# A change to a kernel

A Trainium2 kernel in Tile. Each change is traced through the code before it is run; then its result is given, and at the end why.

## The inputs

From the reference program:

~~~python
D_MODEL = 2048
BATCH = 1
SEQ = 256
DEPTH = 1
HEAD_DIM = 128
NSA_HEADS = 8
NSA_KV_HEADS = 2
CMP_LEN = 32
CMP_STRIDE = 16
CMP_HIDDEN = 2 * HEAD_DIM
SEL_BLOCK = 64
SEL_TOP_N = 16
NSA_WINDOW = 512
NSA_Q_CHUNK = 64
SWA_HEADS = 8
SWA_KV_HEADS = 2
SWA_WINDOW = 128
MOBA_HEADS = 8
MOBA_KV_HEADS = 2
MOBA_BLOCK = 256
MOBA_TOP_K = 3
MOBA_Q_CHUNK = 16
BAND_BLOCK = 128
N_BUCKETS = 32
BUCKET_MAX_DIST = 128
TOTAL_HEADS = NSA_HEADS + SWA_HEADS + MOBA_HEADS
N_BRANCHES = 3
MIX_WIDTH = NSA_HEADS * HEAD_DIM
D_FF = 4 * D_MODEL
RMS_EPS = 1e-6
NEG_INF = -1e30
FORCE_SCORE = 1e30
TINY = 1e-30
SPLIT_POINTS = tuple(int(v) for v in np.cumsum(SPLIT_SIZES)[:-1])
D_IN = sum(SPLIT_SIZES)
MEM_LEN = 256
EPS = 1e-6
POOL_WINDOWS = (2, 4, 8, 16)
POOL_GROUP_DIM = D_MODEL // 8
POOL_DIM = POOL_GROUP_DIM * len(POOL_WINDOWS)
HGRN_DK = 128
HGRN_DV = 128
HGRN_HEADS = D_MODEL // 256
HGRN_DIM = HGRN_HEADS * HGRN_DK
MIX_DIM = POOL_DIM + HGRN_DIM
IN_DIM = POOL_DIM + 4 * HGRN_DIM
def setup_inputs(seed=0):
    out = dict(first_inputs(seed))
    for name, value in second_inputs(seed + 1).items():
        if name != "x":
            out[name + "_2"] = value
    return out
def setup_inputs(seed=0):
    import zlib
    import numpy as np
    out = dict(_drawn_inputs(seed))
    spreads = {}
    factors = {'cmp_pos': 2.849,
     'swa_sinks': 8.0,
     'norm_mix': 7.232,
     'pool_scale_2': 3.863,
     'hgrn_norm_2': 8.0,
     'norm_xattn_2': 6.613,
     'norm_mem_2': 4.675,
     'norm_final_2': 7.973,
     'norm_mlp': 3.277,
     'norm_ffn_2': 8.0}
    for name, (base, spread) in spreads.items():
        noise = np.random.default_rng([zlib.crc32(name.encode()), seed]).standard_normal(out[name].shape)
        drawn = base * np.exp(spread * noise) if base else spread * noise
        out[name] = jnp.asarray(drawn.astype(out[name].dtype))
    for name, factor in factors.items():
        out[name] = (out[name] * factor).astype(out[name].dtype)
    return out
~~~

## The kernel

This version passes the check below.

~~~python
import math
from contextlib import ExitStack
import numpy as np
import concourse.bass as bass
import concourse.tile as tile
from concourse import mybir
F32 = mybir.dt.float32
F32R = mybir.dt.float32r
I32 = mybir.dt.int32
U8 = mybir.dt.uint8
AF = mybir.ActivationFunctionType
ALU = mybir.AluOpType
AX = mybir.AxisListType
PSUM = bass.MemoryType.PSUM
DRAM = bass.MemoryType.DRAM
D = 2048
S = 256
P = 128
HD = 128
KK = 2
CB = 512
EPS = 1e-6
TINY = 1e-30
NEG = -1e30
N_LEVELS = 8
def _blocks(w, cols=None):
    w = np.asarray(w)
    k, n = w.shape
    w = w.reshape(k // (P * KK), KK, P, n // CB, CB)
    return np.ascontiguousarray(w.transpose(3, 0, 2, 1, 4))
def _col(v):
    v = np.asarray(v).reshape(-1)
    return np.ascontiguousarray(v.reshape(-1, P).T)
def _nat(x):
    return np.ascontiguousarray(np.asarray(x).reshape(2, P, -1).transpose(1, 0, 2))
def _trans(x):
    x = np.asarray(x).reshape(S, -1).T
    return np.ascontiguousarray(x.reshape(-1, P, S).transpose(1, 0, 2))
def _bucket(dist):
    n = np.maximum(dist, 0)
    ratio = np.log(np.maximum(n, 1).astype(np.float32) / np.float32(16)) / np.float32(math.log(8.0))
    large = np.minimum(16 + (ratio * np.float32(16)).astype(np.int32), 31)
    return np.where(n < 16, n, large)
def _constants():
    f = np.float32
    c = {}
    m = np.arange(512)
    dist = m - 255
    c["c_onehot"] = (_bucket(dist)[None, :] == np.arange(32)[:, None]).astype(f)
    row = np.zeros((24, 512), f)
    row[:, dist < 0] = NEG
    row[8:16, dist >= 128] = NEG
    c["c_maskrow"] = row
    t = np.arange(S)
    ok = (t[:, None] - (np.arange(15) * 16 + 31)[None, :] >= 0).astype(f)
    c["c_cmpmask"] = np.ascontiguousarray(ok.reshape(2, P, 15).transpose(1, 0, 2))
    hm = np.zeros((P, 8), f)
    hm[np.arange(P), np.arange(P) // 16] = 0.5
    c["c_headmask"] = hm
    c["c_ident"] = np.eye(P, dtype=f)
    s = np.arange(P)
    lm = np.zeros((N_LEVELS + 1, P, P), f)
    msk = np.zeros((N_LEVELS, P, P), f)
    lm[0] = s[:, None] > s[None, :]
    lm[N_LEVELS] = s[:, None] <= s[None, :]
    msk[0] = np.eye(P)
    for lv in range(1, N_LEVELS):
        w = P >> lv
        ref = (s // (2 * w)) * (2 * w) + w - 1
        up = (s // w) % 2 == 1
        a = (s[:, None] > ref[None, :]) & (s[:, None] <= s[None, :])
        b = (s[:, None] > s[None, :]) & (s[:, None] <= ref[None, :])
        lm[lv] = np.where(up[None, :], a, b)
        same = (s[:, None] // (2 * w)) == (s[None, :] // (2 * w))
        msk[lv] = same & (~up)[:, None] & up[None, :]
    lm = np.concatenate([lm[:N_LEVELS], lm[N_LEVELS:], lm[1:4]])
    c["c_levels"] = np.ascontiguousarray(lm.transpose(1, 0, 2))
    c["c_levelmask"] = np.ascontiguousarray(msk.transpose(1, 0, 2))
    band = np.zeros((4, S, S), f)
    for g, w in enumerate((2, 4, 8, 16)):
        d = t[None, :] - t[:, None]
        cnt = np.minimum(t + 1, w).astype(f)
        band[g] = ((d >= 0) & (d < w)).astype(f) / cnt[None, :] - (d == 0).astype(f)
    c["c_band"] = np.ascontiguousarray(band.reshape(4, 2, P, S).transpose(2, 1, 0, 3))
    c["c_before"] = (s[:, None] < s[None, :]).astype(f)
    c["c_iota"] = np.ascontiguousarray(np.broadcast_to(np.arange(S, dtype=f)[None, :], (P, S)))
    c["c_down4"] = np.ascontiguousarray(np.broadcast_to(np.array([4, 3, 2, 1], f)[None, :], (P, 4)))
    return c
def _prepare(i):
    g = {k: np.asarray(v) for k, v in i.items()}
    a = {}
    a["x_nat"] = _nat(g["x"])
    a["x_tr"] = _trans(g["x"])
    a["mem_nat"] = _nat(g["mem_2"])
    a["mem_tr"] = _trans(g["mem_2"])
    for n in ("norm_mix", "norm_mlp", "norm_mix_2", "norm_xattn_2", "norm_mem_2", "pool_scale_2"):
        a[n] = _col(g[n])
    a["norm_ffn_col"] = _col(g["norm_ffn_2"])
    for n in ("norm_final", "norm_ffn_2", "norm_final_2"):
        a[n + "_row"] = g[n].reshape(1, D)
    a["hgrn_norm_2"] = g["hgrn_norm_2"].reshape(1, P)
    a["hgrn_lb"] = g["hgrn_lb_logits_2"]
    a["sinks"] = g["swa_sinks"].reshape(1, 8)
    a["rel_bias"] = g["rel_bias"]
    a["pos_tr"] = np.ascontiguousarray(g["cmp_pos"][0].transpose(2, 0, 1))
    w1 = g["cmp_w1"][0].reshape(2, 8, 4, P, 256)
    a["cmp_w1"] = np.ascontiguousarray(w1.transpose(0, 1, 3, 2, 4))
    a["cmp_w2"] = np.ascontiguousarray(g["cmp_w2"][0].reshape(2, 2, P, P).transpose(2, 0, 1, 3))
    w = g["w_in"][0]
    o = np.cumsum([0, 1024, 256, 256, 256, 256, 256, 256, 24, 1024, 256, 256, 1024, 256, 256, 6144])
    (aq, akc, avc, aks, avs, akw, avw, ag, bq, bk, bv, cq, ck, cv, mg) = [
        w[:, o[j]:o[j + 1]] for j in range(15)]
    a["w_in"] = _blocks(np.concatenate([aks, akw, aq, akc, avc, avs, avw, bk, bv, bq, ck, cv, cq, mg], axis=1))
    a["w_agate"] = np.ascontiguousarray(ag.reshape(16, P, 24).transpose(1, 0, 2))
    a["w_branch"] = np.stack([_blocks(g["w_branch"][0, m]) for m in range(3)])
    a["w_out"] = _blocks(g["w_out"][0])
    a["w_mlp_in"] = _blocks(g["w_mlp_in"][0])
    a["w_mlp_out"] = np.stack([_blocks(g["w_mlp_out"][0][c * D:(c + 1) * D]) for c in range(4)])
    w = g["w_in_2"][0]
    u, q, f, iv, gg = [w[:, j * 1024:(j + 1) * 1024] for j in range(5)]
    a["w_in_2"] = _blocks(np.concatenate([q, f, iv, gg, u], axis=1))
    a["pool_w"] = np.ascontiguousarray(g["pool_w_2"][0].reshape(4, 2, P, 256).transpose(2, 0, 1, 3))
    a["w_out_2"] = _blocks(g["w_out_2"][0])
    for n in "qkvo":
        a["xw" + n] = _blocks(g["xattn_w" + n + "_2"][0])
    r = np.concatenate([g["router_group_2"][0], g["router_expert_2"][0]], axis=1)
    a["router"] = np.ascontiguousarray(r.reshape(16, P, 20).transpose(1, 0, 2))
    a["w_gate"] = np.stack([_blocks(g["w_gate_2"][0, e])[0] for e in range(16)])
    a["w_up"] = np.stack([_blocks(g["w_up_2"][0, e])[0] for e in range(16)])
    a["w_down"] = np.stack([_blocks(g["w_down_2"][0, e]) for e in range(16)])
    a.update(_constants())
    return a
class Operand:
    def __init__(self, alloc, kt, name, n=S):
        self.per = 1024 // n
        self.hi = [alloc([self.per, n], F32R, name + "h") for _ in range(kt // self.per)]
        self.lo = [alloc([self.per, n], F32R, name + "l") for _ in range(kt // self.per)]
    def at(self, k, ts):
        g, j = divmod(k, self.per)
        return self.hi[g][:, j, ts], self.lo[g][:, j, ts]
    def group(self, k0, n, ts):
        g, j = divmod(k0, self.per)
        return self.hi[g][:, j:j + n, ts], self.lo[g][:, j:j + n, ts]
def tile_model(ctx, tc, A, out, dbg=None, upto=99):
    nc = tc.nc
    sb = ctx.enter_context(tc.tile_pool(name="sb", bufs=1))
    ps = ctx.enter_context(tc.tile_pool(name="ps", bufs=1, space=PSUM))
    dr = ctx.enter_context(tc.tile_pool(name="dr", bufs=1, space=DRAM))
    V, SC, G, T = nc.vector, nc.scalar, nc.gpsimd, nc.tensor
    N_RAW, N_HI, N_LO, N_S4, N_S2 = 6, 4, 4, 26, 6
    N_L = 6
    N_GATHER = 4
    def s4(shape, dt=F32, name="s4"):
        return sb.tile([P] + shape, dt, tag="S4", bufs=N_S4, name=name)
    def s2(shape, dt=F32, name="s2"):
        assert int(np.prod(shape)) <= 512
        return sb.tile([P] + shape, dt, tag="S2", bufs=N_S2, name=name)
    def own(tag, bufs, shape, dt=F32):
        return sb.tile([P] + shape, dt, tag=tag, bufs=bufs, name=tag)
    def s1(shape, dt=F32, name="s1"):
        assert int(np.prod(shape)) <= 256
        return sb.tile([P] + shape, dt, tag="S1", bufs=4, name=name)
    def tiny(shape, dt=F32, name="tn", bufs=16):
        assert int(np.prod(shape)) <= 8
        return sb.tile([P] + shape, dt, tag="tiny", bufs=bufs, name=name)
    def keep(shape, name, dt=F32, p=P):
        return sb.tile([p] + shape, dt, tag="k_" + name, name=name)
    def const(name, eng=None, dt=F32):
        a = A[name]
        t = sb.tile(list(a.shape), dt, tag="k_" + name, name=name)
        (eng or nc.gpsimd).dma_start(t, a)
        return t
    def acc(name="acc"):
        return ps.tile([P, CB], F32, tag="acc", bufs=4, name=name)
    def misc(name="ms", dt=F32):
        return ps.tile([P, CB], dt, tag="ms", bufs=3, name=name)
    def turn(name="tr"):
        return ps.tile([P, CB], F32, tag="tr", bufs=1, name=name)
    def bc(ap, n):
        return ap.unsqueeze(len(ap.shape)).to_broadcast(list(ap.shape) + [n])
    def row_all(name, off, n):
        a = A[name]
        return bass.AP(tensor=a.tensor, offset=a.offset + off, ap=[[0, P], [1, n]])
    def dump(name, ap):
        if dbg is not None and name in dbg:
            nc.sync.dma_start(dbg[name], ap)
    def wtile(src, shape, eng=None):
        raw = sb.tile([P] + shape, F32, tag="raw", bufs=N_RAW, name="raw")
        (eng or nc.sync).dma_start(raw, src)
        hi = sb.tile([P] + shape, F32R, tag="whi", bufs=N_HI, name="whi")
        SC.copy(hi, raw)
        lo = sb.tile([P] + shape, F32R, tag="wlo", bufs=N_LO, name="wlo")
        V.tensor_sub(lo, raw, hi.bitcast(F32))
        return hi, lo
    def mm3(o, x, wh, wl, first, last):
        xh, xl = x
        T.matmul(o, xh, wh, start=first, stop=False)
        T.matmul(o, xh, wl, start=False, stop=False)
        T.matmul(o, xl, wh, start=False, stop=last)
    TS = [slice(0, P), slice(P, 2 * P)]
    def dense_block(x, kt, src):
        p = [acc(), acc()]
        for kq in range(kt // KK):
            wh, wl = wtile(src[kq], [KK, CB])
            for k in range(KK):
                kk = kq * KK + k
                for t in range(2):
                    mm3(p[t], x.at(kk, TS[t]), wh[:, k], wl[:, k], kk == 0, kk == kt - 1)
        return p
    def split(dst, src, scale=None):
        h, l = dst
        if scale is None:
            SC.copy(h, src)
            V.tensor_sub(l, src, h.bitcast(F32))
        else:
            SC.mul(h, src, scale)
            V.scalar_tensor_tensor(l, src, scale, h.bitcast(F32), op0=ALU.mult, op1=ALU.subtract)
    def transposed(nat, n=4, mk=None):
        p = (mk or turn)("tp")
        for j in range(n):
            T.transpose(p[:, j * P:(j + 1) * P], nat[:, j * P:(j + 1) * P], ident)
        return p[:, :n * P].rearrange("p (j t) -> p j t", j=n)
    def operand(kt, name):
        return Operand(s4, kt, name)
    def norm_operand(dst, k0, t, nat, gain):
        p = transposed(nat)
        y = s2([4, P], name="gx")
        V.tensor_mul(y, p, bc(gain[:, k0:k0 + 4], P))
        split(dst.group(k0, 4, TS[t]), y)
    def sumsq(ss, t, j, src):
        sq = s2([CB], name="sq")
        SC.activation(sq, src, AF.Square, accum_out=ss[:, t, j:j + 1])
    def rstd_of(ss, n, name, m=2):
        v = keep([m], "rsv" + name)
        V.tensor_reduce(v, ss, op=ALU.add, axis=AX.X)
        return rstd_from(v, n, name, m)
    def rstd_from(v, n, name, m=2):
        r = keep([m], "rsr" + name)
        q = keep([m], "rsq" + name)
        V.tensor_scalar(v, v, 1.0 / n, EPS, op0=ALU.mult, op1=ALU.add)
        G.tensor_tensor(r, v, mhalf[:, 0:1].to_broadcast([P, m]), op=ALU.pow)
        V.tensor_mul(q, r, r)
        V.tensor_mul(q, q, v)
        V.tensor_scalar(q, q, -0.5, 1.5, op0=ALU.mult, op1=ALU.add)
        V.tensor_mul(r, r, q)
        return r
    def times(r, c, name):
        y = keep([r.shape[1]], name)
        V.tensor_scalar(y, r, c, None, op0=ALU.mult)
        return y
    gain1 = const("norm_mix", nc.sync)
    ident = const("c_ident")
    mhalf = keep([1], "mhalf")
    V.memset(mhalf, -0.5)
    h1 = operand(16, "h1")
    for c in range(4):
        cs = slice(4 * c, 4 * c + 4)
        xt = s4([4, S], name="xt")
        nc.sync.dma_start(xt, A["x_tr"][:, cs])
        V.tensor_mul(xt, xt, bc(gain1[:, cs], S))
        split(h1.group(4 * c, 4, slice(0, S)), xt)
    def gated(tiles, after):
        for tl in tiles:
            flat = tl.rearrange("p a b -> p (a b)") if len(tl.shape) == 3 else tl
            V.tensor_copy(flat[:, 0:1], after)
    def load_nat(name, eng, after=None):
        ts = []
        for nb in range(4):
            x = s4([2, CB], name="xn")
            if after is not None:
                gated([x], after)
            eng.dma_start(x, A[name][:, :, nb * CB:(nb + 1) * CB])
            ts.append(x)
        return ts
    def stats(tiles, name):
        ss = keep([2, 4], "ss" + name)
        for nb in range(4):
            for t in range(2):
                sumsq(ss, t, nb, tiles[nb][:, t])
        return rstd_of(ss, D, name)
    r1 = stats(load_nat("x_nat", nc.gpsimd), "n1")
    rq = times(r1, HD ** -0.5, "rq")
    rh = times(r1, 0.5, "rh")
    relb = const("rel_bias")
    oneh, mrow, brow = [s2([CB], name="b%d" % j) for j in range(3)]
    nc.gpsimd.dma_start(oneh[:32], A["c_onehot"])
    nc.gpsimd.dma_start(mrow[:24], A["c_maskrow"])
    pb = misc("pb")
    T.matmul(pb[:24, :], relb, oneh[:32], start=True, stop=True)
    V.tensor_add(brow[:24], pb[:24, :], mrow[:24])
    bdr = dr.tile([24, CB], F32, name="bdr")
    nc.gpsimd.dma_start(bdr, brow[:24])
    def bias_tile(h0, nh=4, j0=0, n=S, after=None):
        b = s4([nh, n], name="bias")
        if after is not None:
            gated([b], after)
        src = bass.AP(tensor=bdr.tensor, offset=bdr.offset + h0 * CB + 384 - j0 - n, ap=[[1, P], [CB, nh], [1, n]])
        nc.gpsimd.dma_start(b, src)
        return b
    def backward(b, h0, nh, c, n, step=1):
        base = b[:, h0, c:c + 1]
        return bass.AP(tensor=base.tensor, offset=base.offset,
                       ap=[list(base.ap[0]), [b.shape[2], nh], [-step, n]])
    def evac_nat(p, scale, mk=None):
        y = own("nat", 3, [CB])
        SC.mul(y, p, scale)
        return y
    def block_T(p, dst, j0, scale):
        for t in range(2):
            tp = transposed(evac_nat(p[t], scale[:, t:t + 1]))
            V.tensor_copy(dst[:, j0:j0 + 4, TS[t]], tp)
    def evac_block(p, scale, name):
        y = s4([2, CB], name=name)
        for t in range(2):
            SC.mul(y[:, t], p[t], scale[:, t:t + 1])
        return y
    W = A["w_in"]
    akT = s4([4, S], name="akT")
    block_T(dense_block(h1, 16, W[0]), akT, 0, r1)
    def q_blocks(w, name):
        qs = []
        for j in range(2):
            q = s4([4, S], name=name)
            block_T(dense_block(h1, 16, w[j]), q, 0, rq)
            qs.append(q)
        return qs
    aqT = q_blocks(W[1:3], "aqT")
    acT = s4([4, S], name="acT")
    block_T(dense_block(h1, 16, W[3]), acT, 0, r1)
    av = evac_block(dense_block(h1, 16, W[4]), r1, "av")
    wag = s2([16, 24], name="wag")
    nc.gpsimd.dma_start(wag, A["w_agate"])
    wagh = s2([16, 24], F32R, name="wagh")
    wagl = s2([16, 24], F32R, name="wagl")
    split((wagh, wagl), wag)
    agate = keep([2, 24], "agate")
    for t in range(2):
        p = misc("pag")
        for k in range(16):
            mm3(p[:, :24], h1.at(k, TS[t]), wagh[:, k], wagl[:, k], k == 0, k == 15)
        SC.activation(agate[:, t], p[:, :24], AF.Tanh, scale=rh[:, t:t + 1])
    V.tensor_scalar(agate, agate, 0.5, 0.5, op0=ALU.mult, op1=ALU.add)
    posT = const("pos_tr")
    w2 = s2([2, 2, P], name="cmp_w2")
    nc.gpsimd.dma_start(w2, A["cmp_w2"])
    hm = const("c_headmask")
    cmask = const("c_cmpmask")
    kcm = keep([2, 15], "kcm")
    Vz = s4([8, P], name="Vz")
    for ty in range(2):
        kp = s4([32, 30], name="kp")
        for h in range(2):
            base = acT[:, 2 * ty + h, 0:1]
            src = bass.AP(tensor=base.tensor, offset=base.offset, ap=[list(base.ap[0]), [1, 32], [16, 15]])
            V.tensor_add(kp[:, :, h * 15:(h + 1) * 15], src, bc(posT[:, ty, :], 15))
        st = []
        for half in range(2):
            s = s4([16, 64], F32R, name="cst")
            ls = slice(16 * half, 16 * half + 16)
            V.memset(s[:, :, 30:32].bitcast(F32), 0.0)
            SC.copy(s[:, :, 0:30], kp[:, ls])
            V.tensor_sub(s[:, :, 32:62], kp[:, ls], s[:, :, 0:30].bitcast(F32))
            st.append(s)
        pc = acc("pc")
        for lq in range(8):
            wh, wl = wtile(A["cmp_w1"][ty, lq], [4, 256])
            for l in range(4):
                ll = lq * 4 + l
                s = st[ll // 16][:, ll % 16, 0:62]
                T.matmul(pc[:62, :256], s, wh[:, l], start=ll == 0, stop=False)
                T.matmul(pc[:62, :256], s, wl[:, l], start=False, stop=ll == 31)
        z0, z1, z2 = [s2([256], name="z%d" % j) for j in range(3)]
        SC.copy(z0[:30], pc[32:62, :256])
        V.tensor_add(z0[:30], pc[:30, :256], z0[:30])
        V.tensor_mul(z1[:30], z0[:30], z0[:30])
        V.tensor_scalar(z1[:30], z1[:30], 0.044715, 1.0, op0=ALU.mult, op1=ALU.add)
        V.tensor_mul(z1[:30], z1[:30], z0[:30])
        SC.activation(z2[:30], z1[:30], AF.Tanh, scale=math.sqrt(2.0 / math.pi))
        V.scalar_tensor_tensor(z1[:30], z2[:30], 1.0, z0[:30], op0=ALU.add, op1=ALU.mult)
        pt = misc("pt")
        for k in range(2):
            T.transpose(pt[:, k * 32:k * 32 + 30], z1[:30, k * P:(k + 1) * P], ident[:30, :30])
        zT = s2([2, 30], name="zT")
        V.tensor_copy(zT, pt[:, 0:64].rearrange("p (k c) -> p k c", k=2)[:, :, :30])
        po = misc("po")
        if ty == 0:
            for k in range(2):
                T.matmul(po[:, :30], w2[:, 0, k], zT[:, k], start=k == 0, stop=k == 1)
            V.tensor_scalar(kcm.rearrange("p a b -> p (a b)"), po[:, :30], 0.5, None, op0=ALU.mult)
        else:
            ze = s2([2, 8, 16], name="ze")
            V.memset(ze, 0.0)
            for k in range(2):
                for kv in range(2):
                    src = zT[:, k, kv * 15:(kv + 1) * 15].unsqueeze(1).to_broadcast([P, 4, 15])
                    V.tensor_copy(ze[:, k, kv * 4:(kv + 1) * 4, 0:15], src)
            for k in range(2):
                T.matmul(po[:, :P], ze[:, k].rearrange("p a b -> p (a b)"), w2[:, 1, k], start=k == 0, stop=k == 1)
            V.tensor_mul(Vz, po[:, :P].unsqueeze(1).to_broadcast([P, 8, P]), bc(hm, P))
    def probs(qT, h0, kT, bias, t, gate=None, sink=None):
        nh = 4 if t == 0 else 2
        nk = P * (t + 1)
        Ps = []
        for b in range(4 // nh):
            hl = b * nh
            hh = h0 + hl
            sp = misc("sp")
            sv = sp.rearrange("p (h k) -> p h k", h=nh)
            for j in range(nh):
                T.matmul(sv[:, j], qT[:, hl + j, TS[t]], kT[:, :nk], start=True, stop=True)
            L = own("L", N_L, [nh, nk])
            V.tensor_add(L, sv, backward(bias, hl, nh, nk - 1, nk))
            nm = tiny([nh], name="nm")
            V.tensor_reduce(nm, L, op=ALU.max, axis=AX.X, negate=True)
            if sink is not None:
                V.tensor_tensor(nm, nm, sink[0][:, hh:hh + nh], op=ALU.min)
            sm = tiny([nh], name="sm")
            for j in range(nh):
                SC.activation(L[:, j], L[:, j], AF.Exp, bias=nm[:, j:j + 1], accum_out=sm[:, j:j + 1])
            if sink is not None:
                e = tiny([nh], name="es")
                V.tensor_add(e, sink[1][:, hh:hh + nh], nm)
                SC.activation(e, e, AF.Exp)
                V.tensor_add(sm, sm, e)
            V.tensor_scalar(sm, sm, TINY, None, op0=ALU.max)
            V.reciprocal(sm, sm)
            if gate is not None:
                V.tensor_mul(sm, sm, gate[:, hh:hh + nh])
            V.tensor_mul(L, L, bc(sm, nk))
            Ps.append(L)
        pt = s4([t + 1, CB], name="PT")
        for kb in range(t + 1):
            tp = misc("tp")
            for j in range(4):
                T.transpose(tp[:, j * P:(j + 1) * P], Ps[j // nh][:, j % nh, kb * P:(kb + 1) * P], ident)
            SC.copy(pt[:, kb], tp)
        return pt
    def pv(o, pt, v, t, first, last):
        for kb in range(t + 1):
            T.matmul(o, v[:, kb], pt[:, kb], start=first and kb == 0, stop=last and kb == t)
    def as4(p):
        return p.rearrange("p (j t) -> p j t", j=4)
    biases = [bias_tile(0), bias_tile(4)]
    bias_far = bias_tile(0, 8, S, P)
    bra = operand(8, "bra")
    ptc = s2([2, P], name="ptc")
    for t in range(2):
        sp = misc("spc")
        sv = sp[:, :P].rearrange("p (h c) -> p h c", h=8)
        for h in range(8):
            T.matmul(sv[:, h, :15], aqT[h // 4][:, h % 4, TS[t]], kcm[:, h // 4], start=True, stop=True)
        L = s2([8, 16], name="Lc")
        V.memset(L, 0.0)
        Lv = L[:, :, :15]
        c0, near = (96, 7) if t == 0 else (224, 15)
        for kv in range(2):
            hs = slice(4 * kv, 4 * kv + 4)
            V.tensor_add(Lv[:, hs, :near], sv[:, hs, :near], backward(biases[kv], 0, 4, c0, near, 16))
        if t == 0:
            V.tensor_add(Lv[:, :, 7:], sv[:, :, 7:15], backward(bias_far, 0, 8, 112, 8, 16))
        nm = tiny([8], name="nm")
        V.tensor_reduce(nm, Lv, op=ALU.max, axis=AX.X)
        V.tensor_sub(Lv, Lv, bc(nm, 15))
        SC.activation(Lv, Lv, AF.Exp)
        V.tensor_mul(Lv, Lv, cmask[:, t].unsqueeze(1).to_broadcast([P, 8, 15]))
        sm = tiny([8], name="sm")
        V.tensor_reduce(sm, Lv, op=ALU.add, axis=AX.X)
        V.tensor_scalar(sm, sm, TINY, None, op0=ALU.max)
        V.reciprocal(sm, sm)
        V.tensor_mul(sm, sm, agate[:, t, 0:24:3])
        V.tensor_mul(Lv, Lv, bc(sm, 15))
        tp = misc("tpc")
        T.transpose(tp[:, :P], L.rearrange("p a b -> p (a b)"), ident)
        V.tensor_copy(ptc[:, t], tp[:, :P])
    for kv in range(2):
        h0 = 4 * kv
        for t in range(2):
            psel = probs(aqT[kv], h0, akT[:, kv], biases[kv], t, gate=agate[:, t, 1:24:3])
            pwin = probs(aqT[kv], h0, akT[:, 2 + kv], biases[kv], t, gate=agate[:, t, 2:24:3])
            o = misc("o")
            pv(o, psel, av[:, :, kv * P:(kv + 1) * P], t, True, False)
            pv(o, pwin, av[:, :, 256 + kv * P:256 + (kv + 1) * P], t, False, False)
            for j in range(4):
                T.matmul(o[:, j * P:(j + 1) * P], Vz[:, h0 + j], ptc[:, t], start=False, stop=j == 3)
            split(bra.group(h0, 4, TS[t]), as4(o))
    if dbg and "bra" in dbg:
        dump_op(nc, dbg["bra"], bra)
    if upto <= 1:
        return
    snk = keep([8], "snk")
    nc.gpsimd.dma_start(snk, row_all("sinks", 0, 8))
    nsnk = keep([8], "nsnk")
    V.tensor_scalar(nsnk, snk, -1.0, None, op0=ALU.mult)
    def plain_branch(w, h_off, name, sink=None):
        p = dense_block(h1, 16, w[0])
        kT = s4([2, S], name=name + "kT")
        v = s4([2, S], name=name + "v")
        for t in range(2):
            y = own("nat", 3, [CB])[:, :S]
            SC.mul(y, p[t][:, :S], r1[:, t:t + 1])
            SC.mul(v[:, t], p[t][:, S:], r1[:, t:t + 1])
            V.tensor_copy(kT[:, :, TS[t]], transposed(y, 2))
        qT = q_blocks(w[1:3], name + "q")
        op = operand(8, name)
        for kv in range(2):
            bias = bias_tile(h_off + 4 * kv, after=qT[kv][:, 0, 0:1])
            for t in range(2):
                pp = probs(qT[kv], 4 * kv, kT[:, kv], bias, t, sink=sink)
                o = misc("o")
                pv(o, pp, v[:, :, kv * P:(kv + 1) * P], t, True, True)
                split(op.group(4 * kv, 4, TS[t]), as4(o))
        return op
    brb = plain_branch(W[5:8], 8, "brb", sink=(nsnk, snk))
    brc = plain_branch(W[8:11], 16, "brc")
    for n, op in (("brb", brb), ("brc", brc)):
        if dbg and n in dbg:
            dump_op(nc, dbg[n], op)
    if upto <= 2:
        return
    mixed = [s4([2, CB], name="mixed") for _ in range(4)]
    mixT = None
    for m, op in enumerate((bra, brb, brc)):
        if m == 2:
            mixT = operand(16, "mixT")
        for nb in range(4):
            pg = dense_block(h1, 16, W[11 + 4 * m + nb])
            gate = []
            for t in range(2):
                g = s2([CB], name="mg")
                SC.activation(g, pg[t], AF.Tanh, scale=rh[:, t:t + 1])
                gate.append(g)
            py = dense_block(op, 8, A["w_branch"][m, nb])
            for t in range(2):
                if m == 0:
                    V.scalar_tensor_tensor(mixed[nb][:, t], gate[t], 1.0, py[t], op0=ALU.add, op1=ALU.mult)
                else:
                    V.scalar_tensor_tensor(gate[t], gate[t], 1.0, py[t], op0=ALU.add, op1=ALU.mult)
                    V.tensor_add(mixed[nb][:, t], mixed[nb][:, t], gate[t])
                if m == 2:
                    split(mixT.group(4 * nb, 4, TS[t]), transposed(mixed[nb][:, t]), 0.5)
    if dbg and "mixT" in dbg:
        dump_op(nc, dbg["mixT"], mixT)
    if upto <= 3:
        return
    gain2 = const("norm_mlp")
    x = load_nat("x_nat", nc.gpsimd, mixed[0][:, 0, 0:1])
    h2 = operand(16, "h2")
    def residual_block(nb, p, ss, h, gain):
        for t in range(2):
            V.tensor_add(x[nb][:, t], x[nb][:, t], p[t])
            finish_block(nb, t, ss, h, gain)
    def finish_block(nb, t, ss, h, gain):
        sumsq(ss, t, nb, x[nb][:, t])
        norm_operand(h, 4 * nb, t, x[nb][:, t], gain)
    def dump_x(name):
        if dbg and name in dbg:
            for nb in range(4):
                nc.sync.dma_start(dbg[name][:, :, nb * CB:(nb + 1) * CB], x[nb])
    ss2 = keep([2, 4], "ss2")
    for nb in range(4):
        residual_block(nb, dense_block(mixT, 16, A["w_out"][nb]), ss2, h2, gain2)
    r2 = rstd_of(ss2, D, "n2")
    dump_x("x1")
    if upto <= 4:
        return
    def mlp_in(c):
        hid = operand(16, "hid")
        for nb in range(4):
            p = dense_block(h2, 16, A["w_mlp_in"][4 * c + nb])
            for t in range(2):
                y = s2([CB], name="hn")
                SC.activation(y, p[t], AF.Relu, scale=r2[:, t:t + 1])
                V.tensor_mul(y, y, y)
                split(hid.group(4 * nb, 4, TS[t]), transposed(y))
        return hid
    gain3 = const("norm_mix_2")
    h3 = None
    ssa, ssb = keep([2, 4], "ssa"), keep([2, 4], "ssb")
    hids = [mlp_in(0)]
    for c in range(4):
        if c < 3:
            hids.append(mlp_in(c + 1))
        if c == 3:
            h3 = operand(16, "h3")
        for nb in range(4):
            if c == 3:
                gf = s2([CB], name="gf")
                gated([gf], hids[3].hi[nb].bitcast(F32)[:, 0, 0:1])
                nc.gpsimd.dma_start(gf, row_all("norm_final_row", nb * CB, CB))
            p = dense_block(hids[c], 16, A["w_mlp_out"][c, nb])
            for t in range(2):
                xt = x[nb][:, t]
                V.tensor_add(xt, xt, p[t])
                if c == 3:
                    sumsq(ssa, t, nb, xt)
                    V.tensor_mul(xt, xt, gf)
                    sumsq(ssb, t, nb, xt)
                    norm_operand(h3, 4 * nb, t, xt, gain3)
    ra = rstd_of(ssa, D, "na")
    vb = keep([2], "vb")
    V.tensor_reduce(vb, ssb, op=ALU.add, axis=AX.X)
    V.tensor_mul(vb, vb, ra)
    V.tensor_mul(vb, vb, ra)
    rab = rstd_from(vb, D, "nb")
    V.tensor_mul(rab, rab, ra)
    dump_x("x2")
    if upto <= 5:
        return
    W = A["w_in_2"]
    rab_h = times(rab, 0.5, "rab_h")
    one = keep([1], "one")
    V.memset(one, 1.0)
    lev = s4([8, P], F32R, name="lev")
    lev8 = s2([4, P], F32R, name="lev8")
    for dst, k0 in ((lev, 0), (lev8, 8)):
        n = dst.shape[1]
        raw = s4([n, P], name="levraw")
        gated([raw], rab[:, 0:1])
        nc.gpsimd.dma_start(raw, A["c_levels"][:, k0:k0 + n])
        SC.copy(dst, raw)
    lmask = keep([N_LEVELS, P], "lmask", U8)
    lmf = s4([N_LEVELS, P], name="lmf")
    gated([lmf], rab[:, 0:1])
    nc.gpsimd.dma_start(lmf, A["c_levelmask"])
    V.tensor_copy(lmask, lmf)
    hgn = keep([P], "hgn")
    nc.gpsimd.dma_start(hgn, row_all("hgrn_norm_2", 0, P))
    mixT2 = operand(16, "mixT2")
    def hgrn_half(hb):
        l0, d, lm = [s2([CB], name="lb%d" % j) for j in range(3)]
        gated([l0, d], rab[:, 0:1])
        nc.gpsimd.dma_start(l0, row_all("hgrn_lb", hb * CB, CB))
        nc.gpsimd.dma_start(d, row_all("hgrn_lb", 1024 + hb * CB, CB))
        V.tensor_sub(d, d, l0)
        V.scalar_tensor_tensor(l0, d, -1.0, d, op0=ALU.mult, op1=ALU.max)
        SC.activation(l0, l0, AF.Exp, scale=-1.0)
        SC.activation(l0, l0, AF.Ln, bias=one)
        V.scalar_tensor_tensor(l0, d, 0.0, l0, op0=ALU.max, op1=ALU.add)
        V.tensor_sub(lm, d, l0)
        def b2(ap):
            return ap.unsqueeze(1).to_broadcast([P, 2, CB])
        f = evac_block(dense_block(h3, 16, W[2 + hb]), rab, "f")
        a = s4([2, CB], name="a")
        b = s4([2, CB], name="b")
        V.scalar_tensor_tensor(a, f, -1.0, f, op0=ALU.mult, op1=ALU.max)
        SC.activation(a, a, AF.Exp, scale=-1.0)
        SC.activation(a, a, AF.Ln, bias=one)
        V.scalar_tensor_tensor(a, f, 0.0, a, op0=ALU.min, op1=ALU.subtract)
        V.tensor_sub(f, a, f)
        V.tensor_add(f, f, b2(lm))
        SC.activation(f, f, AF.Exp)
        V.tensor_add(a, a, b2(d))
        V.scalar_tensor_tensor(b, a, -1.0, a, op0=ALU.mult, op1=ALU.max)
        SC.activation(b, b, AF.Exp, scale=-1.0)
        SC.activation(b, b, AF.Ln, bias=one)
        V.scalar_tensor_tensor(a, a, 0.0, b, op0=ALU.max, op1=ALU.add)
        V.tensor_sub(a, a, b2(l0))
        lf = (s4([2, CB], F32R, name="lfh"), s4([2, CB], F32R, name="lfl"))
        split(lf, a)
        def silu2(p, name):
            y = s4([2, CB], name=name)
            for t in range(2):
                th = s2([CB], name="th")
                SC.activation(th, p[t], AF.Tanh, scale=rab_h[:, t:t + 1])
                SC.mul(y[:, t], p[t], rab[:, t:t + 1])
                V.scalar_tensor_tensor(y[:, t], th, 1.0, y[:, t], op0=ALU.add, op1=ALU.mult)
            return y
        q = silu2(dense_block(h3, 16, W[hb]), "q")
        qT = s4([4, S], name="qT")
        kT = s4([4, S], name="kT")
        for t in range(2):
            V.tensor_scalar(qT[:, :, TS[t]], transposed(q[:, t]), 0.5, None, op0=ALU.mult)
            V.tensor_copy(kT[:, :, TS[t]], transposed(f[:, t]))
        v = evac_block(dense_block(h3, 16, W[4 + hb]), rab, "v")
        g = silu2(dense_block(h3, 16, W[6 + hb]), "g")
        for t in range(2):
            V.tensor_mul(as4(g[:, t]), as4(g[:, t]), hgn.unsqueeze(1).to_broadcast([P, 4, P]))
        o2 = [s2([4, P], name="o2") for _ in range(2)]
        for h in range(4):
            hd = slice(h * P, (h + 1) * P)
            sc = s2([3, P], name="sc")
            V.memset(sc[:, 0:2], 0.0)
            E0 = []
            for t in range(2):
                E = s4([8, P], name="E")
                for half in range(2):
                    pl = misc("pl")
                    lv = lev8 if t == 1 and half == 0 else lev[:, 4 * half:4 * half + 4]
                    T.matmul(pl, lf[0][:, t, hd], lv, start=True, stop=False)
                    T.matmul(pl, lf[1][:, t, hd], lv, start=False, stop=True)
                    SC.activation(E[:, 4 * half:4 * half + 4], as4(pl), AF.Exp)
                qt, kt = qT[:, h, TS[t]], kT[:, h, TS[t]]
                V.tensor_mul(E[:, 0], E[:, 0], kt if t == 0 else qt)
                for l in range(1, N_LEVELS):
                    w = P >> l
                    ev, kv, qv = [z.rearrange("p (b u w) -> p b u w", u=2, w=w) for z in (E[:, l], kt, qt)]
                    V.tensor_mul(ev[:, :, 0], ev[:, :, 0], kv[:, :, 0])
                    V.tensor_mul(ev[:, :, 1], ev[:, :, 1], qv[:, :, 1])
                E0.append(E)
                for half in range(2):
                    sp = misc("hs")
                    for j in range(4):
                        l = 4 * half + j
                        lhs, rhs = (kt, qt) if l == 0 else (E[:, l], E[:, l])
                        T.matmul(sp[:, j * P:(j + 1) * P], lhs, rhs, start=True, stop=True)
                    for j in range(4):
                        V.copy_predicated(sc[:, t], lmask[:, 4 * half + j], sp[:, j * P:(j + 1) * P])
            sp = misc("ho")
            T.matmul(sp[:, :P], E0[0][:, 0], E0[1][:, 0], start=True, stop=True)
            V.tensor_copy(sc[:, 2], sp[:, :P])
            po = misc("o")
            T.matmul(po[:, 0:P], sc[:, 0], v[:, 0, hd], start=True, stop=True)
            T.matmul(po[:, P:2 * P], sc[:, 1], v[:, 1, hd], start=True, stop=False)
            T.matmul(po[:, P:2 * P], sc[:, 2], v[:, 0, hd], start=False, stop=True)
            for t in range(2):
                V.tensor_copy(o2[t][:, h], po[:, t * P:(t + 1) * P])
        for t in range(2):
            sq = s2([4, P], name="sq")
            V.tensor_mul(sq, o2[t], o2[t])
            vs = keep([4], "hv%d%d" % (hb, t))
            V.tensor_reduce(vs, sq, op=ALU.add, axis=AX.X)
            r = rstd_from(vs, P, "h%d%d" % (hb, t), 4)
            V.tensor_mul(o2[t], o2[t], as4(g[:, t]))
            V.tensor_mul(o2[t], o2[t], bc(r, P))
            split(mixT2.group(8 + 4 * hb, 4, TS[t]), transposed(o2[t].rearrange("p a b -> p (a b)")), 0.5)
    for hb in range(2):
        hgrn_half(hb)
    u = [evac_block(dense_block(h3, 16, W[8 + j]), rab, "u") for j in range(2)]
    pws = keep([8], "pws")
    nc.gpsimd.dma_start(pws, A["pool_scale_2"])
    for g in range(4):
        band = s2([2, S], name="band")
        pw = s2([2, S], name="pw")
        gated([band, pw], u[g // 2][:, 0, 0:1])
        nc.gpsimd.dma_start(band, A["c_band"][:, :, g])
        nc.gpsimd.dma_start(pw, A["pool_w"][:, g])
        pp = misc("pp")
        for c in range(2):
            cc = 2 * (g % 2) + c
            for s in range(2):
                T.matmul(pp[:, c * S:(c + 1) * S], u[g // 2][:, s, cc * P:(cc + 1) * P], band[:, s],
                         start=s == 0, stop=s == 1)
        pT = s2([2, S], name="pT")
        V.tensor_copy(pT.rearrange("p a b -> p (a b)"), pp)
        po = misc("po")
        for dd in range(2):
            for c in range(2):
                T.matmul(po[:, dd * S:(dd + 1) * S], pw[:, c, dd * P:(dd + 1) * P], pT[:, c], start=c == 0, stop=c == 1)
        for dd in range(2):
            k = 2 * g + dd
            h, l = mixT2.at(k, slice(0, S))
            split((h, l), po[:, dd * S:(dd + 1) * S], pws[:, k:k + 1])
    if dbg and "mixT2" in dbg:
        dump_op(nc, dbg["mixT2"], mixT2)
    if upto <= 6:
        return
    gain5 = const("norm_xattn_2")
    h5 = operand(16, "h5")
    ss5 = keep([2, 4], "ss5")
    for nb in range(4):
        p = dense_block(mixT2, 16, A["w_out_2"][nb])
        for t in range(2):
            V.scalar_tensor_tensor(x[nb][:, t], x[nb][:, t], ra[:, t:t + 1], p[t], op0=ALU.mult, op1=ALU.add)
            finish_block(nb, t, ss5, h5, gain5)
    r5 = rstd_of(ss5, D, "n5")
    dump_x("x3")
    if upto <= 7:
        return
    gm = const("norm_mem_2")
    memh = operand(16, "memh")
    ssm = keep([2, 4], "ssm")
    for c in range(4):
        mt, mn = s4([4, S], name="mt"), s4([2, CB], name="mn")
        gated([mt, mn], mixT2.lo[3].bitcast(F32)[:, 0, 0:1])
        nc.gpsimd.dma_start(mn, A["mem_nat"][:, :, c * CB:(c + 1) * CB])
        nc.gpsimd.dma_start(mt, A["mem_tr"][:, 4 * c:4 * c + 4])
        V.tensor_mul(mt, mt, bc(gm[:, 4 * c:4 * c + 4], S))
        split(memh.group(4 * c, 4, slice(0, S)), mt)
        for t in range(2):
            sumsq(ssm, t, c, mn[:, t])
    rm = rstd_of(ssm, D, "mem")
    r5q = times(r5, (D // 4) ** -0.5, "r5q")
    oT = operand(16, "oT")
    for j in range(4):
        kT = s4([4, S], name="xkT")
        block_T(dense_block(memh, 16, A["xwk"][j]), kT, 0, rm)
        v = evac_block(dense_block(memh, 16, A["xwv"][j]), rm, "xv")
        qT = s4([4, S], name="xqT")
        block_T(dense_block(h5, 16, A["xwq"][j]), qT, 0, r5q)
        sp = misc("xs")
        for t in range(2):
            for k in range(4):
                T.matmul(sp[:, t * S:(t + 1) * S], qT[:, k, TS[t]], kT[:, k], start=k == 0, stop=k == 3)
        sv = sp.rearrange("p (t m) -> p t m", t=2)
        nm, sm = tiny([2], name="nm"), tiny([2], name="sm")
        V.tensor_reduce(nm, sv, op=ALU.max, axis=AX.X, negate=True)
        L = s2([2, S], name="xL")
        for t in range(2):
            SC.activation(L[:, t], sv[:, t], AF.Exp, bias=nm[:, t:t + 1], accum_out=sm[:, t:t + 1])
        V.reciprocal(sm, sm)
        V.tensor_mul(L, L, bc(sm, S))
        tp = misc("tp")
        for mb in range(2):
            for t in range(2):
                T.transpose(tp[:, mb * S + t * P:mb * S + (t + 1) * P], L[:, t, mb * P:(mb + 1) * P], ident)
        pT = s2([2, S], name="xPT")
        V.tensor_copy(pT.rearrange("p a b -> p (a b)"), tp)
        for b in range(2):
            po = misc("xo")
            for dd in range(2):
                d0 = (2 * b + dd) * P
                for mb in range(2):
                    T.matmul(po[:, dd * S:(dd + 1) * S], v[:, mb, d0:d0 + P], pT[:, mb], start=mb == 0, stop=mb == 1)
            split(oT.group(4 * j + 2 * b, 2, slice(0, S)), po.rearrange("p (a b) -> p a b", a=2))
    gain6 = const("norm_ffn_col")
    wr = s2([16, 20], name="wr")
    gated([wr], oT.hi[0].bitcast(F32)[:, 0, 0:1])
    nc.gpsimd.dma_start(wr, A["router"])
    ss6 = keep([2, 4], "ss6")
    hn = []
    hdr = dr.tile([P, 4, 2, CB], F32, name="hdr")
    prt = [misc("prt%d" % t) for t in range(2)]
    for nb in range(4):
        p = dense_block(oT, 16, A["xwo"][nb])
        gr = s2([CB], name="gr")
        gated([gr], oT.hi[nb].bitcast(F32)[:, 0, 0:1])
        nc.gpsimd.dma_start(gr, row_all("norm_ffn_2_row", nb * CB, CB))
        hn.append((s4([2, CB], F32R, name="hnh"), s4([2, CB], F32R, name="hnl")))
        yn = s4([2, CB], name="yn")
        for t in range(2):
            xt = x[nb][:, t]
            V.tensor_add(xt, xt, p[t])
            sumsq(ss6, t, nb, xt)
            y = s2([4, P], name="gx")
            V.tensor_mul(y, transposed(xt), bc(gain6[:, 4 * nb:4 * nb + 4], P))
            V.tensor_mul(yn[:, t], xt, gr)
            split((hn[nb][0][:, t], hn[nb][1][:, t]), yn[:, t])
            for j in range(4):
                k = 4 * nb + j
                T.matmul(prt[t][:, :20], y[:, j], wr[:, k], start=k == 0, stop=k == 15)
        nc.gpsimd.dma_start(hdr[:, nb], yn)
    r6 = rstd_of(ss6, D, "n6")
    dump_x("x4")
    if upto <= 8:
        return
    def small(shape, name):
        return keep(shape, "rt_" + name)
    down4 = const("c_down4")
    before = const("c_before")
    iota = const("c_iota")
    ones = keep([P], "ones")
    V.memset(ones, 1.0)
    dn = down4.unsqueeze(1).to_broadcast([P, 2, 4])
    def first_max(z, name):
        m = small([2], name + "m")
        V.tensor_reduce(m, z, op=ALU.max, axis=AX.X)
        o = small([2, 4], name + "o")
        V.tensor_tensor(o, z, bc(m, 4), op=ALU.is_equal)
        V.tensor_mul(o, o, dn)
        f = small([2], name + "f")
        V.tensor_reduce(f, o, op=ALU.max, axis=AX.X)
        V.tensor_tensor(o, o, bc(f, 4), op=ALU.is_equal)
        return m, o
    lg = small([2, 20], "lg")
    for t in range(2):
        V.tensor_scalar(lg[:, t], prt[t][:, :20], r6[:, t:t + 1], None, op0=ALU.mult)
    gm4, gs4 = small([2], "gm"), small([2], "gs")
    pg = small([2, 4], "pg")
    V.tensor_reduce(gm4, lg[:, :, 0:4], op=ALU.max, axis=AX.X)
    V.tensor_sub(pg, lg[:, :, 0:4], bc(gm4, 4))
    SC.activation(pg, pg, AF.Exp)
    V.tensor_reduce(gs4, pg, op=ALU.add, axis=AX.X)
    V.reciprocal(gs4, gs4)
    V.tensor_mul(pg, pg, bc(gs4, 4))
    ptop, oh = first_max(pg, "g")
    le = small([2, 4, 4], "le")
    V.tensor_mul(le, lg[:, :, 4:20].rearrange("p t (g e) -> p t g e", g=4), bc(oh, 4))
    sel = small([2, 4], "sel")
    V.tensor_reduce(sel, le.rearrange("p t g e -> p t e g"), op=ALU.add, axis=AX.X)
    v1, oh1 = first_max(sel, "a")
    V.scalar_tensor_tensor(sel, oh1, NEG, sel, op0=ALU.mult, op1=ALU.add)
    v2, oh2 = first_max(sel, "b")
    e2, w1 = small([2], "e2"), small([2], "w1")
    V.tensor_sub(e2, v2, v1)
    SC.activation(e2, e2, AF.Exp)
    V.tensor_scalar(w1, e2, 1.0, None, op0=ALU.add)
    V.reciprocal(w1, w1)
    V.tensor_mul(w1, w1, ptop)
    r6h, r62 = times(r6, 0.5, "r6h"), small([2], "r62")
    V.tensor_mul(r62, r6, r6h)
    V.tensor_mul(w1, w1, r62)
    V.tensor_mul(e2, e2, w1)
    comb = small([2, 5], "comb")
    V.tensor_mul(oh1, oh1, bc(w1, 4))
    V.tensor_mul(oh2, oh2, bc(e2, 4))
    V.tensor_add(comb[:, :, 0:4], oh1, oh2)
    V.tensor_copy(comb[:, :, 4], r6h)
    pr = misc("pr")
    T.matmul(pr[:, 0:4], before, oh[:, 0], start=True, stop=True)
    T.matmul(pr[:, 4:8], before, oh[:, 1], start=True, stop=False)
    T.matmul(pr[:, 4:8], ones, oh[:, 0], start=False, stop=True)
    T.matmul(pr[:, 8:12], ones, oh[:, 0], start=True, stop=False)
    T.matmul(pr[:, 8:12], ones, oh[:, 1], start=False, stop=True)
    rk4, rank = small([2, 4], "rk4"), small([2], "rank")
    V.tensor_mul(rk4, pr[:, 0:8].rearrange("p (t g) -> p t g", t=2), oh)
    V.tensor_reduce(rank, rk4, op=ALU.add, axis=AX.X)
    def gather(slot0, members, hn):
        n = len(members)
        N = n * P
        sel = [(s2 if n <= 4 else s4)([n, P], F32R, name="Pm") for _ in range(2)]
        for t in range(2):
            for m, member in enumerate(members):
                V.tensor_scalar(sel[t][:, m], iota[:, slot0:slot0 + P], rank[:, t:t + 1], member[:, t],
                                op0=ALU.is_equal, op1=ALU.mult)
        per = 1024 // N
        hi = [s4([per, N], F32R, name="hgh") for _ in range(16 // per)]
        lo = [s4([per, N], F32R, name="hgl") for _ in range(16 // per)]
        kb = CB // N
        for k0 in range(0, 16, kb):
            for part, op in ((0, hi), (1, lo)):
                pg = acc("pg")
                for j in range(kb):
                    b, c = divmod(k0 + j, 4)
                    for t in range(2):
                        T.matmul(pg[:, j * N:(j + 1) * N], hn[b][part][:, t, c * P:(c + 1) * P],
                                 sel[t].rearrange("p a b -> p (a b)"), start=t == 0, stop=t == 1)
                dst = op[k0 // per][:, k0 % per:k0 % per + kb].rearrange("p a b -> p (a b)")
                if part == 0:
                    SC.copy(dst, pg)
                else:
                    V.tensor_copy(dst, pg)
        got = []
        for m in range(n):
            tp = acc("tp")
            for t in range(2):
                T.transpose(tp[:, TS[t]], sel[t][:, m].bitcast(F32), ident)
            back = s1([2, P], F32R, name="back")
            V.tensor_copy(back.rearrange("p a b -> p (a b)"), tp[:, :S])
            pc = acc("pc")
            for t in range(2):
                T.matmul(pc[:, :5], sel[t][:, m].bitcast(F32), comb[:, t], start=t == 0, stop=t == 1)
            cs = tiny([5], name="cs")
            V.tensor_copy(cs, pc[:, :5])
            ms = slice(m * P, (m + 1) * P)
            got.append((lambda k, ms=ms: (hi[k // per][:, k % per, ms], lo[k // per][:, k % per, ms]), cs, back))
        return got
    def experts(hg, cs, back, weights, last=False):
        ya = [misc("ya") for _ in range(3)] + [turn("ya")]
        for e in range(4):
            wg, wu, wd, eng = weights(e)
            pp = []
            for w in (wg, wu):
                p = acc("gu")
                for kq in range(8):
                    wh, wl = wtile(w[kq], [KK, CB], eng)
                    for k in range(KK):
                        kk = kq * KK + k
                        mm3(p, hg(kk), wh[:, k], wl[:, k], kk == 0, kk == 15)
                pp.append(p)
            sg, hid = s2([CB], name="sg"), s2([CB], name="hid")
            SC.activation(sg, pp[0], AF.Tanh, scale=cs[:, 4:5])
            V.scalar_tensor_tensor(hid, sg, 1.0, pp[0], op0=ALU.add, op1=ALU.mult)
            V.scalar_tensor_tensor(hid, hid, cs[:, e:e + 1], pp[1], op0=ALU.mult, op1=ALU.mult)
            hh, hl = s2([4, P], F32R, name="hh"), s2([4, P], F32R, name="hl")
            split((hh, hl), transposed(hid, 4, acc))
            for nb in range(4):
                for kq in range(2):
                    wh, wl = wtile(wd[nb, kq], [KK, CB], eng)
                    for k in range(KK):
                        kk = kq * KK + k
                        mm3(ya[nb], (hh[:, kk], hl[:, kk]), wh[:, k], wl[:, k],
                            e == 0 and kk == 0, e == 3 and kk == 3)
        for nb in range(4):
            yh, yl = s2([CB], F32R, name="yh"), s2([CB], F32R, name="yl")
            split((yh, yl), ya[nb])
            for t in range(2):
                po = acc("un")
                T.matmul(po, back[:, t], yh, start=True, stop=False)
                T.matmul(po, back[:, t], yl, start=False, stop=True)
                V.tensor_add(x[nb][:, t], x[nb][:, t], po)
    def static(g):
        return lambda e: (A["w_gate"][4 * g + e], A["w_up"][4 * g + e], A["w_down"][4 * g + e], nc.sync)
    for g0 in range(0, 4, N_GATHER):
        got = gather(0, [oh[:, :, g:g + 1] for g in range(g0, g0 + N_GATHER)], hn)
        for g in range(g0, g0 + N_GATHER):
            experts(*got[g - g0], static(g))
    late = got[-1][1][:, 0:1]
    over, osum = small([4], "over"), small([2], "osum")
    V.tensor_scalar(over, pr[:, 8:12], 128.0, None, op0=ALU.is_gt)
    V.tensor_reduce(osum[:, 0:1], over, op=ALU.add, axis=AX.X)
    gi = small([4], "gi")
    V.tensor_scalar(gi, down4, -1.0, 4.0, op0=ALU.mult, op1=ALU.add)
    V.tensor_mul(gi, gi, over)
    V.tensor_reduce(osum[:, 1:2], gi, op=ALU.add, axis=AX.X)
    oint = keep([2], "rt_oint", I32)
    V.tensor_copy(oint, osum)
    mem4, member = small([2, 4], "mem4"), small([2, 1], "member")
    V.tensor_mul(mem4, oh, over.unsqueeze(1).to_broadcast([P, 2, 4]))
    V.tensor_reduce(member[:, :, 0], mem4, op=ALU.add, axis=AX.X)
    any_over = nc.values_load(oint[0:1, 0:1], min_val=0, max_val=1)
    which = nc.values_load(oint[0:1, 1:2], engines=(mybir.EngineType.Activation,), min_val=0, max_val=3)
    with tc.If(any_over > 0):
        def dyn(name, e):
            w = A[name][bass.ds(which * 4 + e, 1)]
            return w.rearrange("a b c p k n -> (a b) c p k n") if len(w.shape) == 6 else w.rearrange(
                "a b p k n -> (a b) p k n")
        hr = []
        for nb in range(4):
            yn = s4([2, CB], name="yn")
            nc.gpsimd.dma_start(yn, hdr[:, nb])
            hr.append((s4([2, CB], F32R, name="hnh"), s4([2, CB], F32R, name="hnl")))
            split(hr[nb], yn)
        got = gather(P, [member], hr)
        experts(*got[0], lambda e: (dyn("w_gate", e), dyn("w_up", e), dyn("w_down", e), nc.scalar))
    dump_x("x5")
    ss7 = keep([2, 4], "ss7")
    for nb in range(4):
        for t in range(2):
            sumsq(ss7, t, nb, x[nb][:, t])
    r7 = rstd_of(ss7, D, "n7")
    for nb in range(4):
        gr = s2([CB], name="gr")
        gated([gr], late)
        nc.gpsimd.dma_start(gr, row_all("norm_final_2_row", nb * CB, CB))
        for t in range(2):
            xt = x[nb][:, t]
            V.scalar_tensor_tensor(xt, xt, r7[:, t:t + 1], gr, op0=ALU.mult, op1=ALU.mult)
            nc.sync.dma_start(out[TS[t], nb * CB:(nb + 1) * CB], xt)
def dump_op(nc, dst, op):
    n = len(op.hi)
    for g in range(n):
        nc.sync.dma_start(dst[0, :, g * op.per:(g + 1) * op.per], op.hi[g].bitcast(F32))
        nc.sync.dma_start(dst[1, :, g * op.per:(g + 1) * op.per], op.lo[g].bitcast(F32))
def _launch(inputs, build):
    import concourse.bacc as _bacc
    import concourse.tile as _tile
    from concourse.bass_utils import run_bass_kernel_spmd as _run
    arrays = {f"in_{k}": v for k, v in _prepare(inputs).items()}
    nc = _bacc.Bacc("TRN2", target_bir_lowering=False, num_devices=1)
    A = {k[3:]: nc.dram_tensor(k, v.shape, mybir.dt.from_np(v.dtype), kind="ExternalInput").ap()
         for k, v in arrays.items()}
    out = nc.dram_tensor("out", (S, D), F32, kind="ExternalOutput").ap()
    with _tile.TileContext(nc) as tc, ExitStack() as ctx:
        tile_model(ctx, tc, A, out)
    r = _run(nc, [arrays], core_ids=[0])
    return r.results[0]["out"].reshape(1, S, D)
def kernel(**inputs):
    return _launch(inputs, tile_model)
~~~

## The check

Each version is built for the chip and then run in the instruction-level simulator with its race detector on. The run must end, and the outputs must be finite and agree with the reference within bounds. A version can fail by a data race, a semaphore race, a deadlock, NaN or inf, wrong values, a read of memory that it has not written, or a refusal by the build. The simulator fills memory that was never written with NaN and refuses most reads of bytes that still belong to an earlier tile. Tile gives a tile its slot at its first write; tiles of one tag take their slots in the order in which the code first writes them, while other ready work may be reordered; a deadlock over slots is found when the kernel is built. The race detector takes semaphore waits and drains, with what follows from them, as order. Queue order serves between TensorE's matmuls and transposes, except in the row-tile case below; on another engine it does not order a compute instruction's write after an earlier compute instruction's read, whatever the distance. It also counts as data races, when nothing orders them, two engines on one PSUM bank and 32-partition quadrant, reads included; two matmuls from different row tiles of one tiling mode into one bank and quadrant; and two Pool instructions in which different Q7 cores both read or both write the same 16 partitions, the cores being counted from each operand's start partition. A wait on an engine's compute instruction covers its earlier compute instructions. Most reads of SBUF or PSUM bytes last written under another tensor's name are refused, padding included.

## Change 1, to the kernel above

~~~diff
--- before.py
+++ after.py
@@ -173,7 +173,7 @@
     def acc(name="acc"):
         return ps.tile([P, CB], F32, tag="acc", bufs=4, name=name)
     def misc(name="ms", dt=F32):
-        return ps.tile([P, CB], dt, tag="ms", bufs=3, name=name)
+        return ps.tile([P, CB], dt, tag="ms", bufs=4, name=name)
     def turn(name="tr"):
         return ps.tile([P, CB], F32, tag="tr", bufs=1, name=name)
     def bc(ap, n):
@@ -216,7 +216,7 @@
             SC.mul(h, src, scale)
             V.scalar_tensor_tensor(l, src, scale, h.bitcast(F32), op0=ALU.mult, op1=ALU.subtract)
     def transposed(nat, n=4, mk=None):
-        p = (mk or turn)("tp")
+        p = (mk or acc)("tp")
         for j in range(n):
             T.transpose(p[:, j * P:(j + 1) * P], nat[:, j * P:(j + 1) * P], ident)
         return p[:, :n * P].rearrange("p (j t) -> p j t", j=n)
@@ -945,7 +945,7 @@
             got.append((lambda k, ms=ms: (hi[k // per][:, k % per, ms], lo[k // per][:, k % per, ms]), cs, back))
         return got
     def experts(hg, cs, back, weights, last=False):
-        ya = [misc("ya") for _ in range(3)] + [turn("ya")]
+        ya = [misc("ya") for _ in range(4)]
         for e in range(4):
             wg, wu, wd, eng = weights(e)
             pp = []
~~~

### Trace

1. Hunks in order.
 - `misc`: tag "ms" goes from `bufs=3` to `bufs=4`. Each tile is [P, 512] fp32, one 2 KiB bank.
 - `transposed`: the default maker changes from `turn` (tag "tr", one bank) to `acc` (tag "acc", four banks).
 - `experts`: `ya` becomes four "ms" tiles instead of three "ms" plus one "tr".

2. PSUM space. Before: 4 + 3 + 1 = 8 banks. The remaining callers of `turn` were the default in `transposed` and the `ya` line; both are gone, and `turn` is now only defined. A tag with no tile takes no slot. After: 4 + 4 = 8 banks of 2 KiB, or 16 KiB per partition, exactly the PSUM size the Trainium skill gives. SBUF is untouched.

3. Can `transposed` starve on "acc" inside `block_T`? `dense_block` takes `p = [acc(), acc()]`, slots 0 and 1. For t=0, `evac_nat(p[0])` reads p[0] into "nat", and tp takes slot 2. For t=1, p[1] is read and tp takes slot 3 or a freed one. `V.tensor_copy(dst...)` frees each tp. The next block's p[0] is first written after these, into a released slot. Peak live in code order: three at most (p[0] not yet released, p[1], tp). It closes with one slot to spare.

4. Other callers of `transposed`.
 - `plain_branch`: p[0], p[1], then `transposed(y, 2)`, copied at once.
 - The mix loop at m=2: pg is consumed by the two Tanh activations before py is first written; tp comes after `V.scalar_tensor_tensor(... py[t] ...)`. At t=0 py[1] and tp are live.
 - `finish_block`: p[1] live plus one tp, read by `V.tensor_mul(y, p, bc(...))`.
 - `mlp_in`, the last MLP chunk, and the `hgrn_half` q and f transposes have the same shape; in the last, nothing else in "acc" is needed.
 - The `xwo` loop: p in "acc" with `prt` in "ms"; two "ms" tiles held, none else wanted there.
 - `experts` already passed `acc` as `mk`; pp[0] and pp[1] are read before tp.
 None holds four "acc" tiles while asking for a fifth.

5. Does "acc" ordering make a cycle with weights? The next block's matmuls queue behind tp's first write. tp needs `SC.mul(y, p, scale)` and "nat" (3 slots), neither of which waits on later "whi"/"wlo" tiles. Earlier `whi` tiles are freed by matmuls into p, already placed. No cycle; only less overlap.

6. Four `ya` tiles take every "ms" slot. Is another "ms" tile live? Yes: `pr = misc("pr")`, whose last reader `V.tensor_scalar(over, pr[:, 8:12], 128.0, ...)` stands after all the static experts. In code order that is 1 + 4 = 5 tiles in 4 slots. `ya[3]` is first written at e=0, nb=3 and must wait for pr's release. The `over` instruction needs only pr and its own `keep` slot "k_rt_over", so it is ready as soon as the `pr` matmuls end and does not depend on any `ya`. Ready work may be reordered ahead of a blocked first write. The count in the passing version was 1 + 3 = 4 in 3 slots, with the same reader the only thing that could free pr; that version builds, so that reader does get hoisted. The new demand is the same excess of one, so no new cycle.

7. `prt` is released by the `lg` reads, which precede pr. For g=1..3, `ya[nb]` waits for the previous group's `split((yh, yl), ya[nb])`, which depends on nothing later. Inside the `If`, pr is already dead, and four "ms" plus two or three "acc" tiles fit.

8. Accumulation bits. `ya[nb]` starts with `e == 0 and kk == 0` and each owns a bank, so one group's start cannot clear another's bits. "acc" banks reused after a transpose begin again with `first`/`start=True`, which clears the bank's bits and overwrites.

9. Reads of unwritten bytes: `p[:, :n * P]` returns only transposed columns (256 for n=2). Operands stay fp32 from SBUF, readers stay VectorE or ScalarE, both legal on PSUM. Reuse of a bank across engines goes through tile release, so no collision arises.

10. Weighing: the riskiest point is `ya[3]` against pr, closed by `over` reading pr independently of the experts. No fault was found; the forecast is that the version builds and agrees with the reference.

Verdict before the run: it passes the check (chance of passing: 91 in 100).

### Result

The version deadlocked.

~~~text
DeadlockException: Deadlock detected!
Tile xqT_16494 (needed by I-16648, InstTensorCopy from kernel.py::311) is waiting for a slot of tag 'S4' of pool 'sb' (bufs=26); all of that tag's slots are held by h5h_14374, h5h_14375, h5h_14376, h5h_14377, h5l_14378, h5l_14379, h5l_14380, h5l_14381, memhh_15075, memhh_15076, memhh_15077, memhh_15078, memhl_15079, memhl_15080, memhl_15081, memhl_15082, oTh_15148, oTh_15149, oTl_15152, oTl_15153, xkT_16182, xn_5845, xn_5848, xn_5851, xn_5854, xv_16491.
Tile acc_16858 (needed by I-16866, InstMatmult from kernel.py::197) is waiting for a slot of tag 'acc' (without tag= or offset=, a tile's tag is its name) of pool 'ps' (bufs=4); all of that tag's slots are held by tp_16643, tp_16651, tp_16844, tp_16852.
Tile whi_16934 (needed by I-16935, InstTensorCopy from kernel.py::191) is waiting for a slot of tag 'whi' (without tag= or offset=, a tile's tag is its name) of pool 'sb' (bufs=4); all of that tag's slots are held by whi_16862, whi_16880, whi_16898, whi_16916.
Tile raw_17046 (needed by I-17047, InstDMACopy from kernel.py::189) is waiting for a slot of tag 'raw' (without tag= or offset=, a tile's tag is its name) of pool 'sb' (bufs=6); all of that tag's slots are held by raw_16932, raw_16950, raw_16968, raw_16986, raw_17010, raw_17028.
If the tiles on a line above must be live at the same time, raise bufs= for their tag or give some of them another tag.
  line 1048, in kernel: return _launch(inputs, tile_model)
  line 1043, in _launch: with _tile.TileContext(nc) as tc, ExitStack() as ctx:
~~~

## Trying a fix

The first line is short in "S4": 8 h5, 8 memh, 4 oT, 4 xn, `xkT` and `xv` fill 26 slots at j=2, so `xqT_16494` waits. The memh tiles end with the `xwv` matmuls of j=3. Those need `acc_16858`, but "acc" is held by tp_16643 and tp_16651 (`xqT`, j=2) and tp_16844 and tp_16852 (`xkT`, j=3, whose copy needs "S4" behind `xqT`). The "whi" and "raw" lines only queue behind that. With `turn`, waiting transposes left "acc" to those matmuls; the default `acc` in `transposed` closed the cycle that steps 3 and 5 missed. A repair must keep two "acc" slots free there. Putting the query transposes in the enlarged "ms" does so, without a 27th 4 KiB "S4" slot or undoing the default.

~~~diff
--- before.py
+++ after.py
@@ -306,7 +306,7 @@
         SC.mul(y, p, scale)
         return y
-    def block_T(p, dst, j0, scale):
-        for t in range(2):
-            tp = transposed(evac_nat(p[t], scale[:, t:t + 1]))
+    def block_T(p, dst, j0, scale, mk=None):
+        for t in range(2):
+            tp = transposed(evac_nat(p[t], scale[:, t:t + 1]), mk=mk)
             V.tensor_copy(dst[:, j0:j0 + 4, TS[t]], tp)
     def evac_block(p, scale, name):
@@ -787,5 +787,5 @@
         v = evac_block(dense_block(memh, 16, A["xwv"][j]), rm, "xv")
         qT = s4([4, S], name="xqT")
-        block_T(dense_block(h5, 16, A["xwq"][j]), qT, 0, r5q)
+        block_T(dense_block(h5, 16, A["xwq"][j]), qT, 0, r5q, misc)
         sp = misc("xs")
         for t in range(2):
~~~

At j=2 the two query transposes wait in "ms"; the j=3 key transposes hold two "acc" slots, and the `xwv` accumulators take the other two. Their matmuls release eight memh tiles, so `xqT` gets its slot. In "ms", two of four slots stay for `xs`, which follows anyway. PSUM stays at eight banks. The remaining risk is a hidden later wait, chiefly `ya[3]` on `pr`, whose reader `over` is independent of the experts. Chance of passing: 88 in 100.

The patched version passed the check.

The pass confirms that moving the cross-attention query transposes to "ms", which the patch does at every j, lets the build order finish; the patched version was not run on a chip. The patch cures the fault. It gives up the `acc` default for one caller. The key transposes may still wait in "acc", with two banks left. "A repair must keep two "acc" slots free there" is too strong: a 27th "S4" slot, if SBUF has room for it, would let the copies into `xqT` drain them. That was not tried.

## Why change 1 failed

The deciding rule, that tiles of one tag are first written in code order while other ready work may run ahead, comes from the check's statement. The key block's copy therefore cannot overtake the query block's. In the passing kernel at most one blocked default transpose could hold a bank, that of "tr"; the accumulators had "acc" to themselves there, so the last readers of memh could run.

On a chip. The build stops while the instructions are being ordered, so no program exists and nothing reaches a chip.

The trace in hindsight. Step 3 failed: "`V.tensor_copy(dst...)` frees each tp" assumes that the copy can always run, although `dst` may itself be waiting for its first "S4" slot. Its "three at most" counts code order, while ready transposes of the next block run ahead.

Step 4 ends "None holds four "acc" tiles while asking for a fifth". Two of the `block_T` calls that it leaves to step 3 together hold all four in the cross-attention loop while the `xwv` block asks for a fifth; neither step examines that loop by itself. Step 5 asks what a tp's writer needs, "`SC.mul(y, p, scale)` and "nat"", and not what its reader needs, so its "No cycle; only less overlap" is false. Step 10 names `ya[3]` as the riskiest point; the message does not concern it.

Adding `operand(16, "h5")`, `operand(16, "memh")`, the x tiles, the oT tiles written so far and `kT`, `v`, `qT` against `N_S4 = 26` would have shown that j=2 can go on only if the j=3 `memh` blocks run ahead of blocked copies. The patched version leaves them the banks to do so.

To carry over. When a change moves short-lived tiles into a tag that other work uses, check whether their reader's destination can be waiting for a slot, and whether the work that would release that slot needs the same tag.
